# A change to a kernel

A Trainium2 kernel in Tile. Each change is traced through the code before it is run; then its result is given, and at the end why.

## The inputs

From the reference program:

~~~python
D_MODEL = 2048
BATCH = 1
SEQ = 512
DEPTH = 1
N_META = 16
MIX_WIDTH = D_MODEL
SSM_WIDTH = MIX_WIDTH // 2
ATTN_WIDTH = MIX_WIDTH - SSM_WIDTH
SSM_GROUP_CH = 16
SSM_GROUPS = SSM_WIDTH // SSM_GROUP_CH
SSM_STATE = 64
ATTN_HEAD_DIM = 64
ATTN_HEADS = ATTN_WIDTH // ATTN_HEAD_DIM
Q_BLOCK = 128
D_FF = (11 * D_MODEL) // 4
CONV_W = 3
IN_PROJ = SSM_WIDTH + 3 * ATTN_WIDTH
RMS_EPS = 1e-6
DT_MIN = 1e-3
DT_MAX = 1e-1
kernel_name = "hymba_s5_stickbreak_convffn"
_first_inputs = setup_inputs
_narrow_inputs = setup_inputs
~~~

The reference program's inputs, by name, type and shape:

~~~text
x: float32 [1, 512, 2048]
meta_tokens: float32 [16, 2048]
norm_mix_g: float32 [1, 2048]
w_in: float32 [1, 2048, 4096]
ssm_lambda_re: float32 [1, 64, 64]
ssm_lambda_im: float32 [1, 64, 64]
ssm_log_dt: float32 [1, 64]
ssm_b_re: float32 [1, 64, 64, 16]
ssm_b_im: float32 [1, 64, 64, 16]
ssm_c_re: float32 [1, 64, 16, 64]
ssm_c_im: float32 [1, 64, 16, 64]
ssm_d: float32 [1, 64, 16]
w_glu: float32 [1, 1024, 1024]
b_glu: float32 [1, 1024]
g_ssm_out: float32 [1, 1024]
g_attn_out: float32 [1, 1024]
w_out: float32 [1, 2048, 2048]
norm_ffn_g: float32 [1, 2048]
w_up: float32 [1, 2048, 11264]
conv_w: float32 [1, 3, 11264]
conv_b: float32 [1, 11264]
w_down: float32 [1, 5632, 2048]
norm_final_g: float32 [2048]
~~~

## The kernel

This version passes the check below. Parts that the changes do not touch are left out, as marked.

~~~python
import math
from contextlib import ExitStack
import numpy as np
import concourse.bass as bass
import concourse.tile as tile
from concourse import mybir
from concourse._compat import with_exitstack
F32 = mybir.dt.float32
F32R = mybir.dt.float32r
BF16 = mybir.dt.bfloat16
I32 = mybir.dt.int32
U32 = mybir.dt.uint32
AF = mybir.ActivationFunctionType
ALU = mybir.AluOpType
PSUM = bass.MemoryType.PSUM
DRAM = bass.MemoryType.DRAM
P = 128
D = 2048
NM = 16
SEQ = 512
L = NM + SEQ
T0 = 14
LT = L - T0
KT = D // P
DFF = 5632
NF = DFF // P
EPS = 1e-6
NC4 = L // 4
NEG = -1.0e30
PERIOD = 1600.0
PERATT = 1100.0
PERX = 1100.0
HOLD = True
MIR = 60
LAGS = (2, 4, 6)
V_GMIX, V_GSSM, V_GATT, V_GFFN, V_GFIN, V_BGLU, V_CB = 0, 16, 24, 32, 48, 64, 72
V_CW = V_CB + 2 * NF
V_N = V_CW + 6 * NF
ORD = [o for p in range(8) for o in (p, p + 8)]
PROD = ("11", "s1", "s2", "s4", "s3", "12", "22")
NEEDS = {"11": ("11",), "s1": ("s1",), "s2": (), "s4": ("12",), "s3": ("s3",), "12": ("12",), "22": ("22",)}
BLOCKS = {"11": ("11",), "12": ("12",), "22": ("22",), "s1": ("21", "22"), "s3": ("21", "11")}
SUMS = {"s2": ("s1", "11"), "s4": ("s2", "12")}
READS = {x: [n for n in SUMS if x in SUMS[n]] + ["split"] for x in PROD}
ND = 6
def build(tc, io, nslots=67, manual=True):
    nc = tc.nc
    ctx = ExitStack()
    with ctx:
        if manual:
            ctx.enter_context(tc.manual_schedule())
        cst = ctx.enter_context(tc.tile_pool(name="cst", bufs=1))
        wp = ctx.enter_context(tc.tile_pool(name="wp", bufs=3))
        sl = ctx.enter_context(tc.tile_pool(name="sl", bufs=nslots))
        psd = ctx.enter_context(tc.tile_pool(name="psd", bufs=3, space=PSUM))
        psz = ctx.enter_context(tc.tile_pool(name="psz", bufs=3, space=PSUM))
        psy = ctx.enter_context(tc.tile_pool(name="psy", bufs=2, space=PSUM))
        dram = ctx.enter_context(tc.tile_pool(name="dram", bufs=1, space=DRAM))
        phase = [None, None]
        def open_phase(name):
            if phase[0] is not None:
                phase[1].__exit__(None, None, None)
            phase[0] = None
            if name:
                phase[1] = tc.tile_pool(name=name, bufs=2)
                phase[0] = phase[1].__enter__()
        def small(shape, tag, dt=F32, bufs=1):
            uid[0] += 1
            return phase[0].tile(list(shape), dt, tag=tag, bufs=bufs, name=f"{tag}_{uid[0]}")
        V, S, G, PE = nc.vector, nc.scalar, nc.gpsimd, nc.tensor
        uid = [0]
        def slot(shape, dt=F32):
            uid[0] += 1
            return sl.tile(list(shape), dt, tag="s", name=f"s{uid[0]}")
        table = [None]
        def act(out, in_, func, **kw):
            if func in (AF.Exp, AF.Ln):
                if table[0] != "explog":
                    S.preload_act_table_set("natural_log_exp_and_others")
                table[0] = "explog"
            elif func not in (AF.Abs, AF.Square, AF.Copy, AF.Identity):
                table[0] = func
            S.activation(out, in_, func, **kw)
        def tt(e, out, a, b, op):
            e.tensor_tensor(out, a, b, op=op)
        def mul(e, out, a, b):
            e.tensor_tensor(out, a, b, op=ALU.mult)
        def add(e, out, a, b):
            e.tensor_tensor(out, a, b, op=ALU.add)
        def sub(e, out, a, b):
            e.tensor_tensor(out, a, b, op=ALU.subtract)
        vec = cst.tile([P, V_N], F32, name="vec")
        def vcol(off, j):
            return vec[:, off + j : off + j + 1]
        consts = cst.tile([P, 2, P], F32, name="consts")
        ident = consts[:, 0, :]
        ones = consts[:, 1, :]
        identb = cst.tile([P, P], BF16, name="identb")
        mask0 = cst.tile([P, P], BF16, name="mask0")
        mask = cst.tile([P, P], BF16, name="mask")
        mask5 = cst.tile([64, 16], F32, name="mask5")
        steady = cst.tile([P, L], F32, name="steady")
        epsc = cst.tile([P, 1], F32, name="epsc")
        def make_consts():
            G.memset(steady, 1.0)
            S.copy(identb, ident)
            for m, base in ((mask0, 12), (mask, 0)):
                t = slot([P, P])
                G.memset(t, 0.0)
                f = slot([P, P])
                G.affine_select(f, t, pattern=[[-1, P]], compare_op=ALU.is_ge, fill=NEG, base=base, channel_multiplier=1)
                S.copy(m, f)
            nc.sync.dma_start(mask5, io["mask5"])
        win_t = lambda c: [io["w_in"][c - 3][:, 8 * i : 8 * i + 8, :] for i in range(2)]
# ... lines 115 to 124 left out
        plan += [io["w_out"][o][:, 8:16, :] for o in ORD]
        plan += [(f, n) for f in range(NF) for n in PROD]
        plan += [io["w_down"][c, o] for c in range(ND) for o in range(KT)]
        for o in range(8):
# ... lines 129 to 134 left out
        def fetch(i):
            if not i < len(plan) or i in done or i in wraw:
                return
            if isinstance(plan[i], tuple):
                f, n = plan[i]
                g = group.setdefault(f, {})
                for blk in NEEDS[n]:
                    if blk in g:
                        continue
                    if blk[0] == "1":
                        g[blk] = wp.tile([P, 8, P], F32, tag="raw", name=f"wu{f}_{blk}")
                    elif blk == "s1":
                        g[blk] = phase[0].tile([P, 8, P], F32, tag="S", bufs=3, name=f"wu{f}_{blk}")
                    else:
                        g[blk] = phase[0].tile([P, 8, P], F32, tag="raw2", bufs=2, name=f"wu{f}_{blk}")
# ... lines 150 to 158 left out
            raw = wp.tile([P, 8, P], F32, tag="raw", name=f"wr{i}")
# ... lines 160 to 162 left out
        def prep(i):
            if not i < len(plan) or i in done or i in ssum:
                return
            fetch(i)
            if not isinstance(plan[i], tuple):
                return
            f, n = plan[i]
            g = group[f]
            def total(a, b):
                uid[0] += 1
                t = phase[0].tile([P, 8, P], F32, tag="S", bufs=3, name=f"S{uid[0]}")
                add(V, t, a, b)
                return t
            if n in SUMS:
                g[n] = total(g[SUMS[n][0]], g[SUMS[n][1]])
            ssum[i] = g[n]
            for x in SUMS.get(n, ()):
                used(f, x, n)
        def used(f, x, by):
            left = group[f].setdefault("left", {k: set(v) for k, v in READS.items()})
            left[x].discard(by)
            if not left[x]:
                del group[f][x], left[x]
            if not left:
                del group[f]
        whi_of = {}
        def split_hi(i):
            if not i < len(plan) or i in done or i in whi_of:
                return
            prep(i)
            raw = ssum[i] if i in ssum else wraw[i]
            n = 8 if i in ssum else plan[i].shape[1]
            hi = wp.tile([P, 8, P], F32R, tag="whi", name=f"wh{i}")
            for r in [slice(0, 3), slice(3, 8)] if i == 0 else [slice(0, n)]:
                S.copy(hi[:, r], raw[:, r])
            whi_of[i] = hi
        def split_lo(i):
# ... lines 200 to 211 left out
            lo = wp.tile([P, 8, P], F32R, tag="wlo", name=f"wl{i}")
            for r in [slice(0, 3), slice(3, 8)] if i == 0 else [slice(0, n)]:
                sub(V, lo[:, r], raw[:, r], hi[:, r].bitcast(F32))
            wsp[i] = (hi, lo)
        def split_w(i):
            if i < len(plan) and i not in done and i not in wsp:
                if i in resident:
                    fetch(i)
                    raw = wraw.pop(i)
                    done.add(i)
                    parts = ([], [])
                    for x in range(2):
                        hi, lo = slot([P, 4, P], F32R), slot([P, 4, P], F32R)
                        S.copy(hi, raw[:, 4 * x : 4 * x + 4, :])
                        sub(V, lo, raw[:, 4 * x : 4 * x + 4, :], hi.bitcast(F32))
                        for y in range(4):
                            parts[0].append(hi[:, y, :])
                            parts[1].append(lo[:, y, :])
                    wsp[i] = parts
                    return
                split_lo(i)
        def next_w():
            i = pos[0]
            pos[0] += 1
            split_w(i)
            split_w(i + 1)
            return wsp.pop(i)
        def ahead():
            split_w(pos[0] + 1)
            fetch(pos[0] + 2)
            fetch(pos[0] + 3)
# ... lines 243 to 246 left out
        def step():
            for g in list(lanes[0]):
                if next(g, "end") == "end":
                    lanes[0].remove(g)
            if not lanes[0]:
                lanes.pop(0)
        def pulse(ns):
            if hold[0]:
                return
            credit[0] += ns
            while credit[0] >= period[0]:
                credit[0] -= period[0]
                if lanes:
                    step()
        def drain():
            while lanes:
                step()
        def mm3(ps, whi, wlo, xhi, xlo, start, stop, **kw):
            PE.matmul(ps, whi, xhi, start=start, stop=False, **kw)
            PE.matmul(ps, whi, xlo, start=False, stop=False, **kw)
            PE.matmul(ps, wlo, xhi, start=False, stop=stop, **kw)
        def bank(shape, pool=psd, tag="d"):
            uid[0] += 1
            return pool.tile(list(shape), F32, tag=tag, name=f"{tag}{uid[0]}")
        turn = [2]
        def dbank(shape):
            turn[0] += 1
            return bank(shape, psy, "y") if len(lanes) == 2 and turn[0] % 5 > 2 else bank(shape)
        def dense(kts, halves, evac, mid=None, cut=lambda x, a, b: x[:, a:b]):
            n = len(kts)
            widths = [int(np.prod(cut(kts[0][0], a, b).shape[1:])) for a, b in halves]
            pss = [dbank([P, x]) for x in widths]
            for k in range(0, n, 8):
                w = next_w()
                for i, (a, b) in enumerate(halves):
                    for j in range(8):
                        xh, xl = kts[k + j]
                        mm3(pss[i], w[0][:, j, :], w[1][:, j, :], cut(xh, a, b), cut(xl, a, b), k + j == 0, k + j == n - 1)
                        if j < 7:
                            pulse(1.4 * widths[i])
                    if i == 0:
                        ahead()
                    if mid:
                        mid(k, i)
                    if k + 8 >= n:
                        evac(pss[i], a, b)
        def rms(*args, **kw):
            for _ in rms_steps(*args, **kw):
                pass
        def rms_steps(out, acc, parts, width, pool=(psy, "y"), last=()):
            n = range(len(parts))
            v, y, t = [[slot([P, 264])[:, : b - a] for a, b in parts] for _ in range(3)]
            for i, (a, b) in enumerate(parts):
                ps = bank([P, b - a], *pool)
                PE.matmul(ps, ones, acc[:, a:b], start=True, stop=not last)
                for x in last:
                    PE.matmul(ps, ones, x, start=False, stop=x is last[-1])
                act(t[i], ps, AF.Ln, bias=epsc, scale=1.0 / width)
                V.tensor_scalar(v[i], ps, 1.0 / width, EPS, op0=ALU.mult, op1=ALU.add)
                ps = None
            yield
            for i in n:
                act(y[i], t[i], AF.Exp, scale=-0.5)
            yield
            for i in n:
                V.scalar_tensor_tensor(t[i], y[i], -0.5, y[i], op0=ALU.mult, op1=ALU.mult)
            for i in n:
                mul(V, t[i], t[i], v[i])
            yield
            for i, (a, b) in enumerate(parts):
                V.scalar_tensor_tensor(out[:, a:b], t[i], 1.5, y[i], op0=ALU.add, op1=ALU.mult)
        def rstd_tile():
            uid[0] += 1
            return cst.tile([P, 528], F32, tag="rstd", bufs=2, name=f"rstd{uid[0]}")
        def acc_square(acc, first, x, n):
            if first:
                act(acc[:, :n], x, AF.Square)
            else:
                q = slot([P, 528])
                act(q[:, :n], x, AF.Square)
                add(G, acc[:, :n], acc[:, :n], q[:, :n])
        def split_high(x, g, n):
            hi, lo = slot([P, n], F32R), slot([P, n], F32R)
            S.mul(hi, x, g)
            return (hi, lo), (lo, x, g, hi)
        def split_low(lo, x, g, hi):
            V.scalar_tensor_tensor(lo, x, g, hi.bitcast(F32), op0=ALU.mult, op1=ALU.subtract)
        def split(x, g=None, n=528):
            hi = slot([P, n], F32R)
            lo = slot([P, n], F32R)
            if g is None:
                S.copy(hi, x)
                sub(V, lo, x, hi.bitcast(F32))
            else:
                S.mul(hi, x, g)
                V.scalar_tensor_tensor(lo, x, g, hi.bitcast(F32), op0=ALU.mult, op1=ALU.subtract)
            return hi, lo
        def ssm_params(sp):
            e = V
            prm = small([P, 3, 32], "prm")
            nc.scalar.dma_start(prm, io["prm"])
            bb = slot([P, 32, 16])
            bi = slot([P, 32, 16])
            cc = slot([P, 32, 16])
            ci = slot([P, 32, 16])
            for t, n in ((bb, "b_re"), (bi, "b_im"), (cc, "c_re"), (ci, "c_im")):
                nc.scalar.dma_start(t, io[n])
            dsk = small([P, 32], "dsk")
            nc.scalar.dma_start(dsk, io["dsk"])
            def new():
                return small([P, 32], "p", bufs=24)
            def ts(a, s1, o1, s2=None, o2=None):
                r = new()
                if o2 is None:
                    e.tensor_scalar(r, a, s1, None, op0=o1)
                else:
                    e.tensor_scalar(r, a, s1, s2, op0=o1, op1=o2)
                return r
            def t2(a, b, op):
                r = new()
                e.tensor_tensor(r, a, b, op=op)
                return r
            def stt(a, s, b, o1, o2):
                r = new()
                e.scalar_tensor_tensor(r, a, s, b, op0=o1, op1=o2)
                return r
            MAGIC = 12582912.0
            def rint(a, scale):
                r = ts(a, scale, ALU.mult, MAGIC, ALU.add)
                return ts(r, MAGIC, ALU.subtract)
            def pexp(x):
# ... lines 378 to 386 left out
                s = ts(n, 127.0, ALU.add, 8388608.0, ALU.mult)
                si = small([P, 32], "pi", I32, bufs=2)
                e.tensor_copy(si, s)
                return stt(q, 1.0, si.bitcast(F32), ALU.add, ALU.mult)
            M, A, SU = ALU.mult, ALU.add, ALU.subtract
            li = prm[:, 1, :]
            lr = small([P, 32], "lr")
            e.tensor_scalar(lr, prm[:, 0, :], -1.0e-4, None, op0=ALU.min)
            delta = yield from pexp(prm[:, 2, :])
            mag = small([P, 32], "mag")
            yield
            pm = yield from pexp(t2(lr, delta, M))
# ... lines 399 to 437 left out
            AK = small([P, 2, 5, 32], "AK")
            sp["AK"] = AK
            G.memset(AK[:, 0, 0, :], 1.0)
            G.memset(AK[:, 1, 0, :], 0.0)
# ... lines 442 to 449 left out
            yield
            ff = small([P, 2, 32], "ff")
            x1 = t2(t2(nr, lr, M), t2(ai, li, M), A)
            e.tensor_tensor(ff[:, 0, :], x1, rden, op=M)
            x1 = t2(t2(ai, lr, M), t2(nr, li, M), SU)
            e.tensor_tensor(ff[:, 1, :], x1, rden, op=M)
            m2 = t2(mag, mag, M)
            mag4 = small([P, 32], "mag4")
            e.tensor_tensor(mag4, m2, m2, op=M)
            sp["mag4"] = mag4
            def cmul_small(o, a, b):
                t1 = small([P, 2, 32], "c1", bufs=2)
                t2_ = small([P, 2, 32], "c2", bufs=2)
                mul(e, t1, a[:, 0:1, :].to_broadcast([P, 2, 32]), b)
                mul(e, t2_, a[:, 1:2, :].to_broadcast([P, 2, 32]), b)
                sub(e, o[:, 0, :], t1[:, 0, :], t2_[:, 1, :])
                add(e, o[:, 1, :], t1[:, 1, :], t2_[:, 0, :])
            yield
            cmul_small(AK[:, :, 2, :], AK[:, :, 1, :], AK[:, :, 1, :])
# ... lines 469 to 471 left out
            def newc():
                return small([P, 2, 32], "cw", bufs=11)
            def csq(a):
                o = newc()
                cmul_small(o, a, a)
                return o
# ... lines 478 to 490 left out
            def table(name, n, w, pw):
                tb = small([P, n, 32], name + "r"), small([P, n, 32], name + "i")
                G.memset(tb[0][:, 0, :], 1.0)
                G.memset(tb[1][:, 0, :], 0.0)
# ... lines 495 to 497 left out
                for ws in pw:
                    yield
                    m = min(k, n - k)
                    t1 = slot([P, 8, 32])
                    t2_ = slot([P, 8, 32])
                    for c in range(2):
                        w0 = ws[:, c : c + 1, :].to_broadcast([P, m, 32])
                        w1_ = ws[:, 1 - c : 2 - c, :].to_broadcast([P, m, 32])
                        mul(e, t1[:, :m], tb[0][:, 0:m], w0)
                        mul(e, t2_[:, :m], tb[1][:, 0:m], w1_)
                        tt(e, tb[c][:, k : k + m], t1[:, :m], t2_[:, :m], SU if c == 0 else A)
                    k += m
                yield
                t1 = slot([P, n, 32])
                t2_ = slot([P, n, 32])
                mul(e, t1, tb[0], tb[0])
                mul(e, t2_, tb[1], tb[1])
                add(e, t1, t1, t2_)
                e.tensor_scalar(t1, t1, -0.5, 1.5, op0=M, op1=A)
                mul(e, tb[0], tb[0], t1)
                mul(e, tb[1], tb[1], t1)
                return tb
            yield
            bbar = [slot([P, 32, 16]) for c in range(2)]
            for c in range(2):
                fc = [ff[:, x, :].unsqueeze(2).to_broadcast([P, 32, 16]) for x in (0, 1)]
                t1, t2_ = slot([P, 32, 16]), slot([P, 32, 16])
                mul(e, t1, fc[0], (bb, bi)[c])
                mul(e, t2_, fc[1], (bb, bi)[1 - c])
                tt(e, bbar[c], t1, t2_, SU if c == 0 else A)
                yield
            sp["bbar"] = bbar
            AR = small([P, 2, 4, 32], "AR")
            for k in range(4):
                S.copy(AR[:, :, k, :], AK[:, :, 4 - k, :])
            sp["AR"] = AR
            yield
            sp["P0"] = yield from table("P0", 12, w1, (w2, w4, w8))
            yield
            sp["P1"] = yield from table("P1", 6, w12, (w24, w48))
            sp["c"] = (cc, ci)
            sp["dsk"] = dsk
            PB = [slot([P, 4, P]) for _ in range(2)]
            HB = [slot([P, 4, P]) for _ in range(4)]
            BB = [slot([P, 4, P]) for _ in range(2)]
            TB = slot([P, 4, P])
            for t in PB + HB + BB + [TB]:
                G.memset(t, 0.0)
            sp["PB"], sp["HB"], sp["BB"], sp["TB"] = PB, (HB[:2], HB[2:]), BB, TB
            yield
        udram = dram.tile([8, 4, 32, 4, NC4], F32, name="udram")
        ydram = dram.tile([8, 4, 32, 4, NC4], F32, name="ydram")
        uready = [0]
        SP, BT = {}, {}
        def ssm_lane():
            open_phase("ssm")
            yield from ssm_params(SP)
            yield from ssm_prep(0, SP)
            for j in range(8):
                while uready[0] <= j:
                    yield
                yield from ssm_main(j, SP, ssm_prep(j + 1, SP) if j < 7 else iter(()))
            open_phase(None)
        halves = [slice(0, 64), slice(64, 128)]
        loaded = {}
        def chunks_in(j):
            if j not in loaded:
                loaded[j] = slot([P, 4, NC4])
                nc.sync.dma_start(loaded[j], udram[j].rearrange("s x q c -> (s x) q c"))
            return loaded[j]
        def ssm_prep(j, sp):
            q0 = 4 * j
            qs = slice(q0, q0 + 4)
            P0, P1 = sp["P0"], sp["P1"]
            BT[j] = bt = {}
            E = [slot([P, 4, NC4]) for _ in range(2)]
            def outer(t, ax):
                return t[:, :, qs].rearrange("p n q -> p q n").unsqueeze(ax).to_broadcast([P, 4, 6, 12])
            def v4(t):
                return t.rearrange("p q (a b) -> p q a b", b=12)
            for c in range(2):
                ta, tb = slot([P, 4, 72]), slot([P, 4, 72])
                mul(V, v4(ta), outer(P1[0], 3), outer(P0[c], 2))
                mul(V, v4(tb), outer(P1[1], 3), outer(P0[1 - c], 2))
                tt(V, E[c][:, :, MIR:], ta, tb, ALU.subtract if c == 0 else ALU.add)
                act(E[c][:, :, MIR - 1 :: -1], E[c][:, :, MIR + 1 : 2 * MIR + 1], AF.Copy, scale=1.0 - 2.0 * c)
                if c == 0:
                    yield
            Dk = slot([P, 4, NC4])
            S.copy(Dk[:, :, 1:], sp["mag4"][:, qs].unsqueeze(2).to_broadcast([P, 4, NC4 - 1]))
            G.memset(Dk[:, :, 0:1], 0.0)
            yield
            full = [P, 4, 4, 16]
            def blk(t):
                return [
                    t[64 * x : 64 * x + 64].rearrange("p q (s i h) -> p s q i h", s=4, i=2)[:, :, :, x, :] for x in range(2)
                ]
            def cplx(c, a, b, out):
                t = [small([P, 256], "x", bufs=4).rearrange("p (s q h) -> p s q h", q=4, h=16) for i in range(2)]
                mul(V, t[0], a[0], b[c])
                mul(V, t[1], a[1], b[1 - c])
                tt(V, t[0], t[0], t[1], ALU.subtract if c == 0 else ALU.add)
                for hf, r in enumerate(halves):
                    S.copy(blk(out)[hf], t[0][r])
            PB, HB, BB = sp["PB"], sp["HB"][j % 2], sp["BB"]
            rep = lambda t: t[:, qs, :].unsqueeze(1).to_broadcast(full)
            kk = [sp["AK"][:, c, 0:4, qs].unsqueeze(3).to_broadcast(full) for c in range(2)]
            rr = [sp["AR"][:, c, :, qs].unsqueeze(3).to_broadcast(full) for c in range(2)]
            cplx(0, kk, [rep(t) for t in sp["c"]], HB[0])
            yield
            cplx(1, kk, [rep(t) for t in sp["c"]], HB[1])
            for c in range(2):
                cplx(c, rr, [rep(t) for t in sp["bbar"]], PB[c])
                for x, r in enumerate(halves):
                    b = sp["bbar"][c][r, qs, :]
                    act(blk(BB[c])[x], b.unsqueeze(1).to_broadcast([64, 4, 4, 16]), AF.Copy, scale=1.0 - 2.0 * c)
                if c == 0:
                    yield
            bt.update(E=E, Dk=Dk, HB=HB)
            yield
        def ssm_main(j, sp, ahead):
            q0 = 4 * j
            bt = BT.pop(j)
            E, Dk, HB = bt["E"], bt["Dk"], bt["HB"]
            PB, BB, TB = sp["PB"], sp["BB"], sp["TB"]
            U = chunks_in(j)
            GT = []
            for c in range(2):
                ps = bank([P, 4, P], psz, "z")
                for q in range(4):
                    PE.transpose(ps[:, q, :], PB[c][:, q, :], ident)
                g = slot([P, 4, P])
                S.copy(g, ps)
                GT.append(g)
            ps = bank([P, 4, P], psz, "z")
            for q in range(4):
                for c in range(2):
                    PE.matmul(
                        ps[:, q, :], BB[c][:, q, :], HB[c][:, q, :],
                        start=q == 0 and c == 0, stop=q == 3 and c == 1, skip_group_check=True,
                    )
            next(ahead, None)
            yield
            Vc = [slot([P, 4, NC4]) for _ in range(2)]
            for c in range(2):
                for x in range(2):
                    pv = bank([P, 2, NC4], psz, "z")
                    for q in range(2):
                        PE.matmul(
                            pv[:, q, :], GT[c][:, 2 * x + q, :], U[:, 2 * x + q, :],
                            start=q == 0, stop=q == 1, skip_group_check=True,
                        )
                    act(Vc[c][:, 2 * x : 2 * x + 2, :], pv, AF.Copy, scale=1.0 - 2.0 * c)
                if c == 0:
                    for s in range(4):
                        r = slice(32 * s, 32 * s + 32)
                        S.copy(TB[r, :, 32 * s :], ps[r, :, 0 : P - 32 * s])
            next(ahead, None)
            yield
            for q in range(4):
                V.scalar_tensor_tensor(
                    TB[:, q, :], ident, sp["dsk"][:, q0 + q : q0 + q + 1], TB[:, q, :], op0=ALU.mult, op1=ALU.add
                )
            next(ahead, None)
            yield
            t = [slot([P, 4, NC4]) for _ in range(4)]
            mul(V, t[0], Vc[0], E[0])
            mul(V, t[1], Vc[1], E[1])
# ... lines 666 to 672 left out
            W = [slot([P, 4, NC4]) for _ in range(2)]
            for c in range(2):
                V.tensor_tensor_scan(
                    W[c].rearrange("p q c -> p (q c)"),
                    Dk.rearrange("p q c -> p (q c)"),
                    Vc[c].rearrange("p q c -> p (q c)"),
                    0.0,
                    op0=ALU.mult,
                    op1=ALU.add,
                )
            yield
            n1 = NC4 - 1
            t = [slot([P, 4, NC4]) for _ in range(4)]
            mul(V, t[0], W[0], E[0])
            mul(V, t[1], W[1], E[1])
            yield
            mul(V, t[2], W[1], E[0])
            mul(V, t[3], W[0], E[1])
            yield
            St = [slot([P, 4, NC4]) for _ in range(2)]
            for c in range(2):
                G.memset(St[c][:, :, 0:1], 0.0)
            add(V, St[0][:, :, 1:], t[0][:, :, :n1], t[1][:, :, :n1])
            sub(V, St[1][:, :, 1:], t[2][:, :, :n1], t[3][:, :, :n1])
            yield
            next(ahead, None)
            yield
            next(ahead, None)
            yield
            del loaded[j]
            if uready[0] > j + 1:
                chunks_in(j + 1)
            Y = slot([P, 4, NC4])
            for x in range(2):
                ps = bank([P, 2, NC4], psz, "z")
                for q in range(2):
                    qq = 2 * x + q
                    PE.matmul(ps[:, q, :], TB[:, qq, :], U[:, qq, :], start=q == 0, stop=False, skip_group_check=True)
                    PE.matmul(ps[:, q, :], HB[0][:, qq, :], St[0][:, qq, :], start=False, stop=False, skip_group_check=True)
                    PE.matmul(ps[:, q, :], HB[1][:, qq, :], St[1][:, qq, :], start=False, stop=q == 1, skip_group_check=True)
                act(Y[:, 2 * x : 2 * x + 2, :], ps, AF.Gelu_apprx_tanh)
            nc.sync.dma_start(ydram[j].rearrange("t x q c -> (t x) q c"), Y)
            for _ in ahead:
                pass
            yield
        qkv = dram.tile([3, 8, P, L], F32, name="qkv")
        QT, KTS, VT = 0, 1, 2
        qkv_ready = [0]
        yatt = [None] * 8
        ydone = dram.tile([8, P, LT], F32, name="ydone")
        def at_tile(n, m):
            return small([P, 528], "at", bufs=6)[:n, :m]
        class Unit:
            def __init__(self, u):
                self.u = u
                self.ks, self.qs, self.vts = [], [], []
                self.st, self.yps = {}, {}
            def load(self, what):
                return_ = []
                for p in range(2):
                    t = slot([P, L])
                    a = 12 if what == QT else 0
                    nc.sync.dma_start(t[:, a:], qkv[what, 2 * self.u + p, :, a:])
                    return_.append(t)
                return return_
            def loads(self):
                self.kf, self.qf, self.vf = self.load(KTS), self.load(QT), self.load(VT)
            def prep(self):
                kf, qf, vf = self.kf, self.qf, self.vf
                self.vf = None
                for t in kf:
                    self.ks.append(split(t))
                yield
                for p in range(2):
                    dct = {}
                    for nm, base, n in (("A", 13, 244), ("B", 257, 256), ("T", 512, 16)):
                        if nm == "T":
                            hl = [small([P, 4, 16], "qt", F32R, bufs=8) for x in range(2)]
                            for x in hl:
                                G.memset(x.bitcast(U32), 0)
                            h0 = 2 * p
                        else:
                            hl = [slot([P, 2, n], F32R) for _ in range(2)]
                            for x in hl:
                                G.memset(x[0:64, 1, :].bitcast(U32), 0)
                                G.memset(x[64:128, 0, :].bitcast(U32), 0)
                            h0 = 0
                        for i in range(2):
                            r = slice(64 * i, 64 * i + 64)
                            S.copy(hl[0][r, h0 + i, :], qf[p][r, base : base + n])
                            sub(V, hl[1][r, h0 + i, :], qf[p][r, base : base + n], hl[0][r, h0 + i, :].bitcast(F32))
                        dct[nm] = (hl[0], hl[1], base)
                    self.qs.append(dct)
                    yield
                for v in vf:
                    vt = slot([P, 4, P])
                    vt4 = small([16, P], "vt4", bufs=4)
                    ps = bank([P, 4, P], psz, "z")
                    for t in range(4):
                        PE.transpose(ps[:, t, :], v[:, P * t : P * t + P], ident)
                    S.copy(vt, ps)
                    ps = bank([16, P], psz, "z")
                    PE.transpose(ps, v[:, 512:528], ident)
                    S.copy(vt4, ps)
                    self.vts.append((vt, vt4))
                    yield
                for p in range(2):
                    yatt[2 * self.u + p] = slot([P, LT])
            chunks = [("A", 13, 116), ("A", 129, 128), ("B", 257, 128), ("B", 385, 128)]
            items = [(0, (0, 1, 2, 3)), (1, (0, 1)), (1, (2, 3))] + [(j, (x,)) for j in (2, 3) for x in range(4)] + [None]
            def stage_a(self, it):
                if it is None:
                    n, m = 64, L
                    z = slot([P, L])[:64]
                    for x in range(2):
                        b = bank([64, 264], psz, "z")
                        for p in range(2):
                            (kh, kl), (qh, ql, _) = self.ks[p], self.qs[p]["T"]
                            for i_, (kk, qq) in enumerate(((kh, qh), (kl, qh), (kh, ql))):
                                PE.matmul(
                                    b, qq.rearrange("p h q -> p (h q)"), kk[:, 264 * x : 264 * x + 264],
                                    start=p == 0 and i_ == 0, stop=p == 1 and i_ == 2,
                                )
                        if x == 0:
                            S.copy(z[:, :264], b)
                        else:
                            S.copy(z[:, 264:512], b[:, :248])
                            add(V, z[:, 512:], b[:, 248:], mask5)
                    z = [z]
                else:
# ... lines 803 to 809 left out
                    for b in zs:
                        PE.matmul(
                            b[:, :, k - P :], identb[:, :n], lead.unsqueeze(1).to_broadcast([P, nh, P]),
                            start=True, stop=False, skip_group_check=True,
                        )
                    for x, hd in enumerate(hs):
                        p, i = hd // 2, hd % 2
                        if j == 0:
# ... lines 818 to 822 left out
                            continue
                        (kh, kl), (qh, ql, base) = self.ks[p], self.qs[p][name]
                        r = slice(a - base, a - base + n)
                        for i_, (qq, kk) in enumerate(((qh, kh), (qh, kl), (ql, kh))):
                            PE.matmul(
                                zs[0][:, x, :], qq[:, i, r], kk[:, :k],
                                start=False, stop=x == nh - 1 and i_ == 2, skip_group_check=True,
                            )
                    if j == 0:
# ... lines 832 to 920 left out
            def stage_d(self, it):
                for j in (2 * self.u, 2 * self.u + 1):
                    if j == 0:
                        acc_a.append(slot([P, 528]))
                    acc_square(acc_a[0], j == 0, yatt[j], LT)
                    if self.u < 3:
                        nc.sync.dma_start(ydone[j], yatt[j])
                        yatt[j] = None
        acc_a, ya = [], [None] * 8
        HT = [(0, 258), (258, 514)]
# ... lines 931 to 936 left out
            def tick(n):
                for _ in range(n):
                    for f, it in todo.pop(now[0], []):
                        f(it)
                    now[0] += 1
                    yield
# ... lines 943 to 980 left out
        HF = [(0, 264), (264, 528)]
        HQ = [(12, 270), (270, 528)]
        accx = slot([P, 528])
        xg, xraw = [], []
        def load_x(k):
            x = slot([P, L])
            nc.sync.dma_start(x, io["xT"][k])
            xraw.append(x)
        def split_x(k):
            xg.append(split(xraw[k], vcol(V_GMIX, k), L))
        def square_x(k):
            if k == 0:
                act(accx[:, :L], xraw[k], AF.Square)
            else:
                q = slot([P, 528])
                act(q[:, :L], xraw[k], AF.Square)
                add(V, accx[:, :L], accx[:, :L], q[:, :L])
            xraw[k] = None
        G.memset(epsc, EPS)
        act(cst.tile([P, 1], F32, name="warm"), epsc, AF.Square)
# ... lines 1001 to 1040 left out
        def evac_u(j, u, ps, a, b):
            uv = u.rearrange("p s c -> p c s")[:, a // 4 : b // 4, :]
            mul(V, uv, ps.rearrange("p (c s) -> p c s", s=4), rstd[:, a:b].rearrange("p (c s) -> p c s", s=4))
            if b == L:
                nc.sync.dma_start(udram[j].rearrange("s x q c -> (x q) s c"), u)
                uready[0] = j + 1
# ... lines 1047 to 1074 left out
                    def evac(ps, a, b):
                        if what == QT:
                            V.scalar_tensor_tensor(t[:, a:b], ps, 0.125, rstd[:, a:b], op0=ALU.mult, op1=ALU.mult)
                        else:
                            mul(V, t[:, a:b], ps, rstd[:, a:b])
# ... lines 1080 to 1084 left out
        HG = [(0, 2), (2, 4)]
# ... lines 1086 to 1094 left out
            def gate(ps, a, b):
                act(sg[:, a:b, :], ps.rearrange("p (t c) -> p t c", t=2), AF.Sigmoid, bias=vcol(V_BGLU, j))
                mul(V, yy[:, 8:].rearrange("p (c t) -> p t c", t=4)[:, a:b, :], yr[:, a:b, 2:], sg[:, a:b, :])
# ... lines 1098 to 1108 left out
        def ssm_done(o, t):
            x = slot([P, LT])
            nc.sync.dma_start(x, io["xT"][o][:, T0:])
            add(G, t, t, x)
            h.append(t)
# ... lines 1114 to 1116 left out
            def evac(ps, a, b):
                if o < 2:
                    S.copy(t[:, a:b], ps)
                else:
                    mul(V, t[:, a:b], ps, rs[:, a:b])
# ... lines 1122 to 1133 left out
        HX = 258
        hres = dram.tile([KT, P, LT], F32, name="hres")
        X = {n: [None] * 8 for n in PROD}
        xg, T1 = {}, {}
        def x_scaled(o):
            nc.gpsimd.dma_start(hres[o], h[o])
            xg[o] = slot([P, LT])
            S.mul(xg[o], h[o], vcol(V_GFFN, o))
            h[o] = None
        def x_sum(p, n):
# ... lines 1144 to 1158 left out
            return x
        def x_hi(p, n):
            x, t = x_sum(p, n), slot([P, 2, HX], F32R)
            S.copy(t[:, 0, :], x)
            X[n][p] = (t[:, 0, :], t[:, 1, :])
            return x, t
        def x_lo(x, t):
            sub(V, t[:, 1, :], x, t[:, 0, :].bitcast(F32))
        EARLY = 5
        def x_lane():
            period[0] = PERX
            for p in range(EARLY):
                while p + 8 not in xg:
                    yield
                last = None
                for n in PROD:
                    x = x_hi(p, n)
                    if last:
                        x_lo(*last)
# ... lines 1178 to 1182 left out
        ncw = cst.tile([P, 3 * NF], F32, name="ncw")
# ... lines 1184 to 1195 left out
        fact = dram.tile([NF, P, SEQ], F32, name="fact")
        queue = []
        def conv(src, w, bias):
            c = slot([P, SEQ])
            yield lambda: act(c, src[:, 2:514], AF.Identity, bias=bias, scale=w[2])
            yield lambda: V.scalar_tensor_tensor(c, src[:, 1:513], w[1], c, op0=ALU.mult, op1=ALU.add)
            yield lambda: V.scalar_tensor_tensor(c, src[:, 0:512], w[0], c, op0=ALU.mult, op1=ALU.add)
            return c
        def gated(f, rg, rv):
            yield lambda: mul(V, rg, rg, rstd_f[:, :LT])
            g = yield from conv(rg, [vcol(V_CW, 3 * f + x) for x in range(3)], vcol(V_CB, f))
            yield lambda: mul(V, rv[:, HX:], rv[:, HX:], rstd_f[:, HX:LT])
            s = slot([P, SEQ])
            yield lambda: act(s, g, AF.Silu)
            v = yield from conv(rv, [ncw[:, 3 * f + x : 3 * f + x + 1] for x in range(3)], vcol(V_CB, NF + f))
            yield lambda: mul(V, s, s, v)
            yield lambda: nc.gpsimd.dma_start(fact[f], s)
        def later(n):
            while n and queue:
                x = next(queue[0], None)
                if x is None:
                    queue.pop(0)
                else:
                    x()
                    n -= 1
        def copy(ps, n):
            t = slot([P, HX])[:, :n]
            S.copy(t, ps)
            return t
        fs, fraw = {}, {}
        h[:] = [None] * KT
        def load_f(f):
            if f < NF:
                fraw[f] = slot([P, SEQ])
                nc.sync.dma_start(fraw[f], fact[f])
        def split_f(f):
            if f < NF:
                fs[f] = split(fraw.pop(f), None, SEQ)
        def load_h(o):
            if o < KT:
                h[o] = slot([P, LT])
                nc.sync.dma_start(h[o], hres[o])
        def up(f):
            ba, bb, bc = bank([P, HX]), bank([P, HX], psz, "z"), None
            rg, rv = slot([P, LT]), slot([P, LT])
            e = 2 * HX - LT
            k = {}
            for i, n in enumerate(PROD):
                if f == 0 and i == 0:
                    for y in [x_hi(p, n) for p in range(EARLY, 8)]:
                        x_lo(*y)
                    acc_square(accf, False, hlast, LT)
                    norm = rms_steps(rstd_f, accf, HT, D)
                w = next_w()
                if n == "12":
                    bc = bank([P, HX], psy, "y")
                ps = {"s1": bb, "s4": bb, "12": bc}.get(n, ba)
                for j in range(8):
                    xh, xl = X[n][j]
                    mm3(ps, w[0][:, j, :], w[1][:, j, :], xh, xl, j == 0 and n in ("11", "s1", "12"), j == 7, skip_group_check=True)
                    if f == 0 and i < 6 and j == 2:
                        xs = [x_hi(p, PROD[i + 1]) for p in range(EARLY, 8)]
                    if f == 0 and i < 6 and j == 4:
                        for y in xs:
                            x_lo(*y)
                        if i == 5:
                            xg.clear()
                        next(norm, None)
                    if j == 3:
                        split_hi(pos[0] + 1)
                        prep(pos[0] + 2)
                        later(2)
                        split_lo(pos[0] + 1)
                        if i == 2:
                            fetch(pos[0] + 4)
                        elif i >= 3:
                            fetch(pos[0] + 4)
                if f == NF - 1:
                    X[n] = None
                    if i == 0:
                        for x in range(6):
                            load_f(x)
                    elif i < 4:
                        split_f(2 * i - 2)
                        split_f(2 * i - 1)
                    elif i < 6:
                        for x in range(3 * i - 12, 3 * i - 9):
                            load_h(x)
                if n == "11":
                    k["p1"] = copy(ps, HX)
                elif n == "s1":
                    k["p5"] = copy(ps[:, e:], HX - e)
                elif n == "s2":
                    k["u2"] = copy(ps[:, e:], HX - e)
                elif n == "s4":
                    add(V, rg[:, HX:], ps[:, e:], k.pop("u2"))
                elif n == "s3":
                    k["u3"] = copy(ps[:, e:], HX - e)
                    add(V, rv[:, HX:], k.pop("u3"), k.pop("p5"))
                elif n == "12":
# ... lines 1296 to 1303 left out
        def preload():
            S.preload_act_table_set("natural_log_exp_and_others")
            table[0] = "explog"
        ws = []
        for c in range(ND):
            for o in range(KT):
                w = next_w()
                ps = bank([P, SEQ])
                for k in range(6):
                    mm3(ps, w[0][:, k, :], w[1][:, k, :], fs[6 * c + k][0], fs[6 * c + k][1], k == 0, k == 5)
                    if k == 2:
                        ahead()
                        f = 6 * c + 6 + o // 2
                        if o < 12 and o % 2 == 0 and f < 6 * ND + 4:
                            load_f(f)
                        if 2 <= o < 14 and o % 2 == 0 and f - 1 < 6 * ND + 4:
                            split_f(f - 1)
                        if c == 0:
# ... lines 1322 to 1326 left out
        for o2 in range(8):
            w = next_w()
            for oo in range(2):
# ... lines 1330 to 1333 left out
                if oo == 0:
                    ahead()
                    ws.append(next_w())
                    ahead()
                    if o2 < 4:
                        load_f(NF - 4 + o2)
# ... lines 1340 to 1348 left out
        def finals(e, x, r, a):
            ot = slot([P, 2, 256])
            for i in range(2):
                mul(e, ot[:, i, :], h[2 * x + i][:, a + 2 : a + 258], r)
            rows = slice(2 * x * P, 2 * x * P + 2 * P)
            nc.sync.dma_start(io["out"][rows, a : a + 256].rearrange("(i p) t -> p i t", i=2), ot)
        def finish():
            yield from rms_steps(rz, accz, [(0, 256)], D)
            for x in range(8):
                finals(V, x, rz[:, :256], 0)
                yield
        rest = []
        for a, b in ((0, 256), (256, 512)):
            for o in range(KT):
# ... lines 1363 to 1370 left out
                if o == 0:
                    act(accz[:, a:b], hs, AF.Square)
                else:
                    q = slot([P, 256])
                    act(q, hs, AF.Square)
                    if a and o > KT - 3:
                        rest.append(q)
                    else:
# ... lines 1379 to 1384 left out
        for _ in fin:
# ... lines 1386 to 1395 left out
def layout(x, meta_tokens, norm_mix_g, w_in, ssm_lambda_re, ssm_lambda_im, ssm_log_dt, ssm_b_re, ssm_b_im,
# ... lines 1397 to 1402 left out
    def blocks(w, cols=None, rows=None):
        if cols is not None:
            w = w[:, cols]
        if rows is not None:
            w = w[rows]
        k, n = w.shape
        return ac(w.reshape(k // P, P, n // P, P).transpose(2, 1, 0, 3))
# ... lines 1410 to 1423 left out
    def put(off, v):
        vec[:, off : off + v.size // P] = v.reshape(-1, P).T
# ... lines 1426 to 1434 left out
    def st(v):
        return v.reshape((32, 2) + v.shape[1:]).transpose((1, 2, 0) + tuple(range(3, v.ndim + 1))).reshape((P, 32) + v.shape[2:])
# ... lines 1437 to 1444 left out
    kk = np.arange(16)
    a["mask5"] = np.tile(np.where(kk[None] < kk[:, None], 0.0, NEG), (4, 1)).astype(f)
    a["consts"] = ac(np.stack([np.eye(P, dtype=f), np.ones((P, P), f)], 1))
    return {k: v.astype(f, copy=False) for k, v in a.items()}
def kernel(**inputs):
    import concourse.bacc as bacc
    from concourse.bass_utils import run_bass_kernel_spmd
    arrays = layout(**{k: np.asarray(v) for k, v in inputs.items()})
    nc = bacc.Bacc("TRN2", target_bir_lowering=False, num_devices=1)
    io = {k: nc.dram_tensor(k, v.shape, F32, kind="ExternalInput").ap() for k, v in arrays.items()}
    io["out"] = nc.dram_tensor("out", (D, SEQ), F32, kind="ExternalOutput").ap()
    with tile.TileContext(nc) as tc:
        build(tc, io)
    r = run_bass_kernel_spmd(nc, [arrays], core_ids=[0])
    return np.ascontiguousarray(r.results[0]["out"].T)[None]
~~~

## The check

Each version is built for the chip and then run in the instruction-level simulator with its race detector on. The run must end, and the outputs must be finite and agree with the reference within bounds. A version can fail by a data race, a semaphore race, a deadlock, NaN or inf, wrong values, a read of memory that it has not written, or a refusal by the build. The simulator fills memory that was never written with NaN and refuses most reads of bytes that still belong to an earlier tile. Tile gives a tile its slot at its first write; tiles of one tag take their slots in the order in which the code first writes them, while other ready work may be reordered; a deadlock over slots is found when the kernel is built.

## Change 1, to the kernel above

~~~diff
--- before.py
+++ after.py
@@ -28,7 +28,8 @@
 NC4 = L // 4
 NEG = -1.0e30
 PERIOD = 1600.0
-PERATT = 1100.0
+PERATT = 950.0
+SLACK = 3
 PERX = 1100.0
 HOLD = True
 MIR = 60
@@ -553,6 +554,8 @@
             open_phase("ssm")
             yield from ssm_params(SP)
             yield from ssm_prep(0, SP)
+            for _ in range(SLACK):
+                yield
             for j in range(8):
                 while uready[0] <= j:
                     yield
@@ -575,44 +578,57 @@
                 return t[:, :, qs].rearrange("p n q -> p q n").unsqueeze(ax).to_broadcast([P, 4, 6, 12])
             def v4(t):
                 return t.rearrange("p q (a b) -> p q a b", b=12)
-            for c in range(2):
+            def rotation(c):
                 ta, tb = slot([P, 4, 72]), slot([P, 4, 72])
                 mul(V, v4(ta), outer(P1[0], 3), outer(P0[c], 2))
                 mul(V, v4(tb), outer(P1[1], 3), outer(P0[1 - c], 2))
                 tt(V, E[c][:, :, MIR:], ta, tb, ALU.subtract if c == 0 else ALU.add)
+            def mirror(c):
                 act(E[c][:, :, MIR - 1 :: -1], E[c][:, :, MIR + 1 : 2 * MIR + 1], AF.Copy, scale=1.0 - 2.0 * c)
-                if c == 0:
-                    yield
-            Dk = slot([P, 4, NC4])
-            S.copy(Dk[:, :, 1:], sp["mag4"][:, qs].unsqueeze(2).to_broadcast([P, 4, NC4 - 1]))
-            G.memset(Dk[:, :, 0:1], 0.0)
-            yield
             full = [P, 4, 4, 16]
             def blk(t):
                 return [
                     t[64 * x : 64 * x + 64].rearrange("p q (s i h) -> p s q i h", s=4, i=2)[:, :, :, x, :] for x in range(2)
                 ]
-            def cplx(c, a, b, out):
-                t = [small([P, 256], "x", bufs=4).rearrange("p (s q h) -> p s q h", q=4, h=16) for i in range(2)]
+            def cplx(c, a, b):
+                t = [small([P, 256], "x", bufs=8).rearrange("p (s q h) -> p s q h", q=4, h=16) for i in range(2)]
                 mul(V, t[0], a[0], b[c])
                 mul(V, t[1], a[1], b[1 - c])
                 tt(V, t[0], t[0], t[1], ALU.subtract if c == 0 else ALU.add)
+                return t[0]
+            def place(t, out):
                 for hf, r in enumerate(halves):
-                    S.copy(blk(out)[hf], t[0][r])
+                    S.copy(blk(out)[hf], t[r])
+            def place_b(c):
+                for x, r in enumerate(halves):
+                    b = sp["bbar"][c][r, qs, :]
+                    act(blk(BB[c])[x], b.unsqueeze(1).to_broadcast([64, 4, 4, 16]), AF.Copy, scale=1.0 - 2.0 * c)
             PB, HB, BB = sp["PB"], sp["HB"][j % 2], sp["BB"]
             rep = lambda t: t[:, qs, :].unsqueeze(1).to_broadcast(full)
             kk = [sp["AK"][:, c, 0:4, qs].unsqueeze(3).to_broadcast(full) for c in range(2)]
             rr = [sp["AR"][:, c, :, qs].unsqueeze(3).to_broadcast(full) for c in range(2)]
-            cplx(0, kk, [rep(t) for t in sp["c"]], HB[0])
-            yield
-            cplx(1, kk, [rep(t) for t in sp["c"]], HB[1])
-            for c in range(2):
-                cplx(c, rr, [rep(t) for t in sp["bbar"]], PB[c])
-                for x, r in enumerate(halves):
-                    b = sp["bbar"][c][r, qs, :]
-                    act(blk(BB[c])[x], b.unsqueeze(1).to_broadcast([64, 4, 4, 16]), AF.Copy, scale=1.0 - 2.0 * c)
-                if c == 0:
-                    yield
+            cc, bb = [rep(t) for t in sp["c"]], [rep(t) for t in sp["bbar"]]
+            rotation(0)
+            yield
+            rotation(1)
+            mirror(0)
+            Dk = slot([P, 4, NC4])
+            S.copy(Dk[:, :, 1:], sp["mag4"][:, qs].unsqueeze(2).to_broadcast([P, 4, NC4 - 1]))
+            G.memset(Dk[:, :, 0:1], 0.0)
+            yield
+            t0 = cplx(0, kk, cc)
+            mirror(1)
+            yield
+            place(t0, HB[0])
+            t0, t1 = cplx(0, rr, bb), cplx(1, kk, cc)
+            yield
+            place(t0, PB[0])
+            t0 = cplx(1, rr, bb)
+            place(t1, HB[1])
+            place_b(0)
+            yield
+            place(t0, PB[1])
+            place_b(1)
             bt.update(E=E, Dk=Dk, HB=HB)
             yield
         def ssm_main(j, sp, ahead):
@@ -702,6 +718,8 @@
             del loaded[j]
             if uready[0] > j + 1:
                 chunks_in(j + 1)
+            for _ in ahead:
+                pass
             Y = slot([P, 4, NC4])
             for x in range(2):
                 ps = bank([P, 2, NC4], psz, "z")
@@ -712,8 +730,6 @@
                     PE.matmul(ps[:, q, :], HB[1][:, qq, :], St[1][:, qq, :], start=False, stop=q == 1, skip_group_check=True)
                 act(Y[:, 2 * x : 2 * x + 2, :], ps, AF.Gelu_apprx_tanh)
             nc.sync.dma_start(ydram[j].rearrange("t x q c -> (t x) q c"), Y)
-            for _ in ahead:
-                pass
             yield
         qkv = dram.tile([3, 8, P, L], F32, name="qkv")
         QT, KTS, VT = 0, 1, 2
@@ -1253,14 +1269,15 @@
                 for j in range(8):
                     xh, xl = X[n][j]
                     mm3(ps, w[0][:, j, :], w[1][:, j, :], xh, xl, j == 0 and n in ("11", "s1", "12"), j == 7, skip_group_check=True)
+                    if f == 0 and i < 6 and j == 0:
+                        xs = [x_hi(p, PROD[i + 1]) for p in range(EARLY, 8)]
                     if f == 0 and i < 6 and j == 2:
-                        xs = [x_hi(p, PROD[i + 1]) for p in range(EARLY, 8)]
-                    if f == 0 and i < 6 and j == 4:
                         for y in xs:
                             x_lo(*y)
                         if i == 5:
                             xg.clear()
-                        next(norm, None)
+                        if i > 1:
+                            next(norm, None)
                     if j == 3:
                         split_hi(pos[0] + 1)
                         prep(pos[0] + 2)
~~~

### Trace

1. The hunks in order.
 - Constants: `PERATT` goes from 1100 to 950 and `SLACK = 3` is new. They set lane pacing only.
 - `ssm_lane`: three bare yields after `ssm_prep(0, SP)`.
 - `ssm_prep`: split into `rotation`, `mirror`, `cplx`, `place`, `place_b`. It touches `E`, `Dk`, `PB`, `HB`, `BB`, and tag `"x"` goes from 4 to 8 buffers of [128, 256] fp32.
 - `ssm_main`: `for _ in ahead` moves from after the `ydram` DMA to before `Y = slot(...)`.
 - `up`, f == 0 only: `x_hi` moves from j == 2 to j == 0, `x_lo` from j == 4 to j == 2, and `next(norm, None)` now runs only for i > 1. It touches `X`, `xg`, tag `"s"` and psy `"y"`.

2. `ssm_prep`, order of writes. `rotation(0)` writes `E[0][:, :, 60:]`. `mirror(0)` reads columns 61..120 and writes 59..0, one step later. `rotation(1)` and `mirror(1)` do the same to `E[1]`. `t0 = cplx(0, kk, cc)` goes to `HB[0]`, then `cplx(0, rr, bb)` to `PB[0]`, `t1 = cplx(1, kk, cc)` to `HB[1]`, and `cplx(1, rr, bb)` to `PB[1]`. In `t0, t1 = cplx(0, rr, bb), cplx(1, kk, cc)` the old `t0` has already been placed. Each destination matches the old code, so no values are swapped.

3. Is a local name captured wrongly? `cc` and `bb` are locals of `ssm_prep`; the `bb` in `ssm_params` belongs to another function. `place_b` reads `BB` and `qs`, both set before its first call. Every name is bound before use.

4. Tag `"x"`: four `cplx` calls with two tiles each make 8 tiles per prep. Tiles 0, 2, 4 and 6 carry results across yields. The next prep asks for its first tile only after the previous generator is exhausted, when `t0` and `t1` are gone. Eight buffers are enough for this ring.

5. Does prep j+1 overwrite `PB` or `BB` while main j needs them? Main j issues its transposes of `PB` and its matmuls with `BB` before its first `next(ahead, None)`. `HB` alternates on `j % 2`. Main's later `HB[0][:, qq, :]` uses parity j, while the prep writes parity j+1. Tile's own dependencies order the single-buffered pair.

6. Number of steps: prep now has six yields. Main shows five `next` calls, and the drain before `Y` runs the rest, including `bt.update`, before `BT.pop(j+1)`. No slot is allocated in that remainder. Part of `ssm_main` is left out, but extra nexts there would do no harm.

7. Space: `"x"` grows by 4096 bytes per partition. Printed tiles:
 - `sl`: 67 × 2112 = 141504.
 - `wp`: 9 × 4096 = 36864.
 - `cst`: about 10480.
 - ssm phase: prm 384, dsk 128, p 3072, pi 256, lr, mag and mag4 384, AK 1280, ff 256, c1 and c2 1024, cw 2816, P0 3072, P1 1536, AR 1024, x 8192, making 23424.
 The total is 212272 against about 212,800, leaving about 530 bytes. Small tiles in the omitted parameter lines could use that up. The printed lines fit, so a refusal stays a possibility and not a finding.

8. `PERATT` changes how many steps run per matmul, and `SLACK` adds three empty steps to the ssm lane. The ssm lane still waits on `uready`. The attention lane's lines are left out, so nothing is concluded from them.

9. `norm` in `up`. `rms_steps` has three yields, hence four segments. Before the change, nexts came at i = 0..5 and the fourth, at i = 3, finished it. Now they come at i = 2, 3, 4 and 5, exactly four, so `rstd_f` is written within f = 0. The visible consumers sit in `gated`. Is the value in time? Yes, unless the omitted tail of `up` uses it directly, and that tail runs after j == 2 of i = 5 anyway.

10. PSUM: the norm's two psy `"y"` banks are used at i = 2 and last read there by the `Ln` activation and the `tensor_scalar`. `bc` takes a `"y"` bank at i = 5, so two buffers suffice.

11. Slots of tag `"s"`. `X` gets one `slot([P, 2, HX], F32R)` per (n, p). They are cleared only at `f == NF - 1`, so 7 × 8 = 56 of the 67 slots fill up during f = 0. Five p values are built early: 35 slots. The last three p values add 3 per product. After `x_hi` in trip i, `X` holds 35 + 3(i + 2): 41 at i = 0, 50 at i = 3, 53 at i = 4, 56 at i = 5.

12. The norm needs `v, y, t`, each of two slots, so 6. Under the old code it ended at i = 3, where `X` is 50. Now it is live at i = 4 and 5. Does that fit?

13. Trip i = 4, j = 0 (`x_hi` for "12"), after segment 2 has run at i = 3:
 - `X`: 53.
 - norm: `v`, `y` and `t` are all still to be read by segment 3's `scalar_tensor_tensor` and `mul(V, t[i], t[i], v[i])`: 6.
 - `k["p1"]`, written at i = 0, and `k["p5"]`, popped only at the end of "s3": 2.
 - `rg`, written at the end of "s4": 1.
 That is 62. The sources for p = 5, 6, 7 of the last product "22" come on top; `xg.clear()` runs only at i == 5. `x_sum` is left out. The two-level sums in `SUMS` point to a stored combination in `T1` plus one `xg` tile per p, or both `xg` tiles per p: 6 slots. The total is 68 against 67.

14. Check on the old peak with the same rules, at i = 3, j = 2: `X` 50, `y` and `t` 4, three sum temporaries, the `T1` or `xg` sources about 7, and `p1`, `p5`, `u2` 3. That gives about 67, equal to `nslots`. The method therefore agrees with a passing kernel that is just full.

15. Trip i = 5, j = 0: `X` 56, `y` and `t` 4, `rg`, `rv` and `p1` 3, then three `x` temporaries. This is 66. The old code had no norm slots at this trip, so it had 4 more to spare.

16. Could a wait clear the shortage? At i = 4 the new `X` tile's first write is `S.copy(t[:, 0, :], x)` on ScalarE. The slots that could free are `v`, after segment 3, and `p5`, after the "s3" evacuation. Segment 3 is issued at j == 2, behind `x_lo` on VectorE, and `x_lo` reads what that copy writes. The code runs under `tc.manual_schedule()`, so the written order stands. The Trainium skill states that VectorE and ScalarE queues are strict FIFO. The copy waits for a slot, `x_lo` waits for the copy, and the release waits behind `x_lo`: a cycle.

17. Weighing. The reshaped `ssm_prep` holds, and its riskiest new access, `place(t0, PB[1])` before `Y`, is closed by the early reads of `PB`. The fault most likely met first is the slot shortage from running the norm alongside the last `X` tiles, found at build time. What remains uncertain is the unseen `x_sum`, which may free a source early, and the about 530 bytes of space. The forecast is a deadlock over slots.

Verdict before the run: it deadlocks (chance of passing: 30 in 100).

### Result

The version deadlocked.

~~~text
DeadlockException: Deadlock detected!
Tile s1416_10371 (needed by I-10372, InstTensorCopy from kernel.py::1178) is waiting for a slot of tag 's' of pool 'sl' (bufs=67); all of that tag's slots are held by s1263_9117, s1265_9130, s1267_9154, s1268_9166, s1274_9195, s1275_9207, s1277_9231, s1282_9274, s1284_9287, s1286_9311, s1287_9323, s1293_9349, s1294_9361, s1296_9375, s1301_9428, s1303_9441, s1305_9465, s1306_9477, s1312_9506, s1313_9518, s1315_9532, s1320_9585, s1322_9598, s1324_9622, s1325_9634, s1327_9648, s1332_9672, s1334_9686, s1339_9739, s1341_9752, s1343_9766, s1344_9791, s1346_9805, s1351_9829, s1353_9843, s1354_9886, s [cut]
Tile wu1_22_10611 (needed by I-10612, InstDMACopy from kernel.py::155) is waiting for a slot of tag 'raw2' of pool 'ffn' (bufs=2); all of that tag's slots are held by wu0_22_10344, wu1_s3_10475.
If the tiles on a line above must be live at the same time, raise bufs= for their tag or give some of them another tag.
  line 1473, in kernel: with tile.TileContext(nc) as tc:
~~~

## Trying a fix

Step 13 found this: `s1416_10371`, blocked at the `x_hi` copy (line 1178), wants one of 67 slots of tag `s`. Likely trip i = 4, as `wu0_22_10344` precedes it. `if i > 1` delays the norm; the `raw2` wait for `wu1_22_10611` likely follows from it. The list is cut.

~~~diff
--- before.py
+++ after.py
@@ -1277,6 +1277,5 @@
                         if i == 5:
                             xg.clear()
-                        if i > 1:
-                            next(norm, None)
+                        next(norm, None)
                     if j == 3:
                         split_hi(pos[0] + 1)
~~~

The four segments of `norm` run at i = 0 to 3 again, so its six slots are gone before trip 4. With `x_hi` still at j == 0 and `x_lo` at j == 2, the printed `s` requests come in the order of the passing kernel, with the same peak. The `y` banks are asked for earlier, at i = 0, before `bc`. The about 530 spare bytes and the reshaped `ssm_prep` remain smaller risks, as scheduling already reached `up`. Chance of passing: 87 in 100.

The patched version passed the check.

The run confirms that unconditional `next(norm, None)` ends the slot shortage; the patched version was not run on a chip. The patch cures the fault: the norm's six slots are free before i = 4. It gives up only the later norm and keeps the earlier `x_hi` and `x_lo`. Raising `nslots` is no printed alternative: a slot costs 2112 bytes and step 7 counts about 530 spare. The earlier hunks were not tested alone.

## Why change 1 failed

Live tiles of one tag cannot exceed `bufs`; the rule is in the message. It bites here because nothing frees the `X` tiles before `f == NF - 1`, and the instructions that lead to the norm's release are written behind the one that waits.

What protected these lines was the norm's end at i = 3. On the items that the printed lines fix (`X`, the norm's tiles and the evacuated results) that kernel held 50 + 4 + 3 = 57 at i = 3, 53 + 0 + 3 = 56 at i = 4 and 56 + 0 + 3 = 59 at i = 5. `x_sum`'s tiles come on top in each version.

On a chip. The build stops while the instructions are being ordered, so no program exists and nothing reaches a chip.

The trace in hindsight. Steps 11 to 13 and 16 decided it: `X` grows, the delayed norm still holds 6 slots at i = 4, and `x_lo` stands in front of the next norm segment. The trace placed the stop at i = 4, j = 0, where the ids likely put it.

Step 14 adds three sum temporaries and about 7 sources where step 13 adds no temporaries and 6 sources; the two steps count different products, "s3" and "12".

The totals "68 against 67" in step 13 and "about 67" in step 14 rest on the left-out `x_sum` and on a guess at the held sources. Firm ground is only the difference: 62 at i = 4 against a peak of 59 at f == 0 in the passing kernel on the same items.

The space doubt of step 7 is settled: the patched version keeps the eight `"x"` buffers and builds.

To carry over. When a generator's steps are moved later in a loop whose other tiles accumulate in the same tag, recount that tag's live tiles at every later trip, and check whether the instruction that leads to a release stands behind the one waiting for a slot.
